# A change to a kernel

A Trainium2 kernel in raw Bass. Each change is traced through the code before it is run; then its result is given, and at the end why.

## The inputs

From the reference program:

~~~python
D_MODEL = 1024
BATCH = 1
SEQ = 256
DEPTH = 2
N_A_LAYERS = DEPTH // 2
N_B_LAYERS = DEPTH - N_A_LAYERS
N_DENSE = (DEPTH + 1) // 2
N_MOE = DEPTH // 2
HGRN_HEADS = 8
HGRN_HEAD_DIM = D_MODEL // HGRN_HEADS
HGRN_CHUNK = 64
NSA_HEADS = 16
NSA_KV_HEADS = 4
NSA_HPG = NSA_HEADS // NSA_KV_HEADS
NSA_HEAD_DIM = D_MODEL // NSA_HEADS
N_BRANCH = 3
CMP_BLOCK = 32
CMP_STRIDE = 16
CMP_HIDDEN = 256
SLC_BLOCK = 64
SLC_TOP = 16
WINDOW = 512
Q_BLOCK = 128
REL_BUCKETS = 32
REL_MAX_DIST = 2048
FFN_DIM = 2816
N_EXPERTS = 8
TOP_K = 2
EXPERT_DIM = 3584
NORM_EPS = 1e-6
NEG_INF = -1e30
FORCE_BONUS = 1e4
kernel_name = "hybrid_hgrn2_nsa_yoco_moe"
_drawn_inputs = setup_inputs
def setup_inputs(seed: int = 0) -> dict:
    key = jax.random.key(seed)
    ks = jax.random.split(key, 32)
    f32 = jnp.float32
    H, dh, G = NSA_HEADS, NSA_HEAD_DIM, NSA_KV_HEADS
    def nrm(k, shape, fan_in):
        return jax.random.normal(k, shape, f32) * fan_in ** -0.5
    def gain(k, shape):
        return 1.0 + 0.02 * jax.random.normal(k, shape, f32)
    return {
        'x': jax.random.normal(ks[0], (BATCH, SEQ, D_MODEL), f32),
        'norm_mix_g': gain(ks[1], (DEPTH, D_MODEL)),
        'norm_ffn_g': gain(ks[2], (DEPTH, D_MODEL)),
        'a_w_in': nrm(ks[3], (N_A_LAYERS, D_MODEL, 4 * D_MODEL), D_MODEL),
        'a_w_out': nrm(ks[4], (N_A_LAYERS, D_MODEL, D_MODEL), D_MODEL),
        'a_onorm_g': gain(ks[5], (N_A_LAYERS, HGRN_HEAD_DIM)),
        'lb_param': 0.1 * jax.random.normal(ks[6], (DEPTH, D_MODEL), f32),
        'kv_norm_g': gain(ks[7], (D_MODEL,)),
        'w_kv': nrm(ks[8], (D_MODEL, N_BRANCH * 2 * G * dh), D_MODEL),
        'k_norm_g': gain(ks[9], (N_BRANCH, dh)),
        'cmp_pos_k': 0.02 * jax.random.normal(ks[10], (CMP_BLOCK, dh), f32),
        'cmp_w1_k': nrm(ks[11], (CMP_BLOCK * dh, CMP_HIDDEN), CMP_BLOCK * dh),
        'cmp_w2_k': nrm(ks[12], (CMP_HIDDEN, dh), CMP_HIDDEN),
        'cmp_pos_v': 0.02 * jax.random.normal(ks[13], (CMP_BLOCK, dh), f32),
        'cmp_w1_v': nrm(ks[14], (CMP_BLOCK * dh, CMP_HIDDEN), CMP_BLOCK * dh),
        'cmp_w2_v': nrm(ks[15], (CMP_HIDDEN, dh), CMP_HIDDEN),
        'b_w_in': nrm(ks[16], (N_B_LAYERS, D_MODEL, H * dh + N_BRANCH * H), D_MODEL),
        'b_w_out': nrm(ks[17], (N_B_LAYERS, H * dh, D_MODEL), H * dh),
        'b_qnorm_g': gain(ks[18], (N_B_LAYERS, dh)),
        'rel_bias': 0.2 * jax.random.normal(ks[19], (REL_BUCKETS, H), f32),
        'ffn_w_gu': nrm(ks[20], (N_DENSE, D_MODEL, 2 * FFN_DIM), D_MODEL),
        'ffn_w_down': nrm(ks[21], (N_DENSE, FFN_DIM, D_MODEL), FFN_DIM),
        'moe_router': nrm(ks[22], (N_MOE, D_MODEL, N_EXPERTS), D_MODEL),
        'moe_w_gu': nrm(ks[23], (N_MOE, N_EXPERTS, D_MODEL, 2 * EXPERT_DIM), D_MODEL),
        'moe_w_down': nrm(ks[24], (N_MOE, N_EXPERTS, EXPERT_DIM, D_MODEL), EXPERT_DIM),
    }
def setup_inputs(seed=0):
    import zlib
    import numpy as np
    out = dict(_drawn_inputs(seed))
    spreads = {}
    factors = {'kv_norm_g': 5.87,
     'k_norm_g': 4.062,
     'cmp_pos_k': 22.76,
     'cmp_pos_v': 35.645,
     'b_qnorm_g': 3.703}
    for name, (base, spread) in spreads.items():
        noise = np.random.default_rng([zlib.crc32(name.encode()), seed]).standard_normal(out[name].shape)
        drawn = base * np.exp(spread * noise) if base else spread * noise
        out[name] = __import__('jax').numpy.asarray(drawn.astype(out[name].dtype))
    for name, factor in factors.items():
        out[name] = (out[name] * factor).astype(out[name].dtype)
    return out
~~~

## The kernel

This version passes the check below. Parts that the changes do not touch are left out, as marked.

~~~python
import math
from contextlib import ExitStack
import numpy as np
import concourse.bass as bass
from concourse import mybir
F32 = mybir.dt.float32
F32R = mybir.dt.float32r
I32 = mybir.dt.int32
U32 = mybir.dt.uint32
ALU = mybir.AluOpType
ACT = mybir.ActivationFunctionType
AX = mybir.AxisListType
P = 128
D = 1024
KC = D // P
T = 256
TT = T // P
BANKS = 8
RING, SLOT = 6, 2048
PAIRS = 3
# ... lines 21 to 26 stand in the diff
HB, G, HP, DH = 16, 4, 4, 64
ORDER = tuple(reversed(range(TT)))
CMP, STRIDE, HID = 32, 16, 256
NCMP = T // STRIDE - 1
# ... lines 31 to 33 left out
E, ED = 8, 3584
# ... lines 35 to 40 left out
WIDE = 1792
# ... lines 42 to 44 left out
PIECE = D // 4
# ... lines 46 to 58 left out
def bucket(dist):
    d = np.maximum(dist, 0)
    exact = BUCKETS // 2
    large = exact + (np.log(np.maximum(d, 1).astype(np.float32) / np.float32(exact))
                     / np.float32(math.log(MAXDIST / exact)) * np.float32(BUCKETS - exact)).astype(np.int32)
    return np.where(d < exact, d, np.minimum(large, BUCKETS - 1))
def constants():
    p = np.arange(P)
    c = {}
    c["ident"] = np.eye(P)
# ... lines 69 to 75 stand in the diff
    c["items"] = np.tile(np.repeat(np.arange(ITEMS), TURNS * E)[None, :], (P, 1))
    c["cand_e"] = np.tile((np.arange(TURNS * E) % E)[None, :], (P, 1))
    c["cand_at"] = np.tile((np.arange(TURNS * E) // E * TILE)[None, :], (P, 1))
    c["own"] = p[:, None] // NCMP == np.arange(HB // 2)[None, :]
    c["seen"] = (p[:, None] + P * np.arange(TT)[None, :]) >= CMP - 1
    return {k: v.astype(np.float32) for k, v in c.items()}
def layout(c):
    at, out = 0, {}
# ... lines 84 to 93 left out
ROW_MIX, ROW_FFN, ROW_KV, ROW_LB = 0, 2 * KC, 4 * KC, 5 * KC
ROW_O, ROW_Q, ROW_K, ROW_POS = 7 * KC, 7 * KC + 1, 7 * KC + 2, 7 * KC + 5
ROWS = ROW_POS + 2 * CMP * DH // P
# ... lines 97 to 100 left out
def job_table():
    used, jobs, turn = [0] * BANKS, {}, [0]
    def job(name, bank=None, among=range(BANKS)):
        if bank is None:
            bank = among[turn[0] % len(among)]
            turn[0] += 1
        jobs[name] = (bank, used[bank])
        used[bank] += 1
    job(("rows", 0), 3)
# ... lines 110 to 138 stand in the diff
    job(("biasw",), 0)
    job(("sum", 1), 7)
    for b in range(4):
        job(("down", b), 4 + b)
    turn[0] = 0
# ... lines 144 to 160 left out
    for tt in ORDER:
# ... lines 162 to 169 left out
    turn[0] = 0
# ... lines 171 to 186 left out
    for b in range(2):
        inner(("y", b), 6 + b)
# ... lines 189 to 195 stand in the diff
        if j:
            names += [("dn", j - 1)]
# ... lines 198 to 210 left out
def trunk(nc, ins, out):
    J, JBASE, JTURN, JPER = job_table()
    HALVES, RAW, RAW_BASE, PAIR, PAIR_BASE = stream_table()
    CPOS, CWIDTH = layout(constants())
    ctx = ExitStack()
    with ctx:
        def sb(name, shape, dt=F32):
            return ctx.enter_context(nc.sbuf_tensor(name, shape, dt))
        def sem(name):
            return ctx.enter_context(nc.semaphore(name))
        ring = sb("ring", [P, RING, SLOT])
        with nc.sbuf_tensor("more", [P, 2 * PAIRS, SLOT], F32) as more:
# ... lines 223 to 225 left out
        with nc.sbuf_tensor("between", [P, 2, KC * T], F32) as between:
            pass
        x_hi = sb("x_hi", [P, KC * T], F32R)
        x_lo = sb("x_lo", [P, KC * T], F32R)
        with nc.sbuf_tensor("silu_g", [P, KC, T], F32) as silu_g:
# ... lines 231 to 233 left out
        xn = sb("xn", [P, KC, T])
        const = sb("const", [P, CWIDTH])
        cols = sb("cols", [P, ROWS])
        rstd = sb("rstd", [P, T])
        eps = sb("eps", [P, 1])
        w_router = sb("w_router", [P, KC, E])
        w_gate = sb("w_gate", [P, KC, 3 * HB])
        x_gain = sb("x_gain", [P, KC])
# ... lines 242 to 247 stand in the diff
        rows_set = ctx.enter_context(nc.semaphore("rows_set"))
        item_rows = nc.dram_tensor("item_rows", (E + 2 * T // TILE, TILE, D), F32, kind="Internal")
        def K(name):
            at, n = CPOS[name]
            return const[:, at:at + n]
        def area(at, *shape, parts=P):
            n = int(np.prod(shape))
            assert at + n <= AR, (at, n)
            v = arena[0:parts, at:at + n]
            if len(shape) == 1:
                return v
            letters = "abcd"[:len(shape)]
            return v.rearrange(f"p ({' '.join(letters)}) -> p {' '.join(letters)}",
                               **{x: s for x, s in zip(letters[1:], shape[1:])})
        x_in = area(0, TT, D)
        rows = area(2048, P)
        x_sq = area(2176, D)
        x_unit = area(3200, TT, D)
        x_ssq, x_rstd = area(5248, TT), area(5250, TT)
        FG = area(0, KC, T)
        BC = area(2048, KC, T)
# ... lines 269 to 283 stand in the diff
        OH = area(2048, 2 * T, parts=BUCKETS + 1)
        biasrow = area(6400, 2 * T, parts=HB)
        OT = xn
# ... lines 287 to 343 left out
        bank_full = [sem(f"bank_full{b}") for b in range(BANKS)]
        bank_free = [sem(f"bank_free{b}") for b in range(BANKS)]
# ... lines 346 to 350 left out
        onehot_loaded, ones_row = sem("onehot_loaded"), sem("ones_row")
# ... lines 352 to 355 left out
        x_hi_ready, x_lo_ready, hid_hi, hid_lo = sem("x_hi_ready"), sem("x_lo_ready"), sem("hid_hi"), sem("hid_lo")
# ... lines 357 to 360 left out
        lb_diff, lb_ready, fgate_ready = sem("lb_diff"), sem("lb_ready"), sem("fgate_ready")
        logf_ready, k_ready, cum_ready = sem("logf_ready"), sem("k_ready"), sem("cum_ready")
# ... lines 363 to 371 stand in the diff
        xkv_ready, shifted, keys_copied, rc_ready = sem("xkv_ready"), sem("shifted"), sem("keys_copied"), sem("rc_ready")
# ... lines 373 to 384 left out
        def free_bank(eng, job):
            b, k = J[job]
            if k:
                eng.wait_ge(bank_free[b], k)
            return b
        def filled(eng, job):
            b, k = J[job]
            eng.wait_ge(bank_full[b], k + 1)
            return b
        def evacuated(eng, job):
            b, k = J[job]
            eng.wait_ge(bank_free[b], k + 1)
# ... lines 397 to 410 left out
        def make_hi(eng, name):
            src = raw_arrived(eng, name)
# ... lines 413 to 416 left out
        def make_lo(eng, name):
# ... lines 418 to 420 left out
        def refill(make, eng, name):
            n = SPLIT.index(name) + PAIRS
            if n < len(SPLIT):
                make(eng, SPLIT[n])
        def refill_after(make, eng, name):
            refill(make, eng, name)
# ... lines 427 to 439 left out
        def chunk_arrived(eng, m, i):
            v, ready, before = chunk_slot(m)
            eng.wait_ge(ready, 16 * (before + m // DEEP + 1) + i * (16 * PER_ITEM // DEEP))
# ... lines 443 to 447 left out
        def item_chunk_used(eng, m, i):
            if m in FILLS:
                b, n = bank_count(FILLS[m], i)
                eng.wait_ge(bank_full[b], n + 1)
            else:
                eng.wait_ge(chunk_used, ALONE.index(m) + 1 + i * len(ALONE))
        def kept(eng, i):
            eng.wait_ge(rows_free, i + 1)
# ... lines 456 to 466 stand in the diff
            if u % 8 == 7:
                filled(eng, ("OT", u // 8))
            else:
                eng.wait_ge(pv_done, u - u // 8 + 1)
        block = ctx.enter_context(nc.Block())
        @block.sync
        def _(sp):
# ... lines 474 to 509 left out
            for n, name in enumerate(HALVES):
# ... lines 511 to 523 left out
                elif kind in ("ga", "up"):
                    at = (FFN if kind == "up" else 0) + 256 * c
# ... lines 526 to 528 left out
                elif kind in ("kv0", "k", "v"):
                    at = 512 * c + (256 if kind == "v" else 0) if kind != "kv0" else 256 * c
# ... lines 531 to 542 left out
            def load_item(i, e, slot_free):
                w_gu = e_gu[bass.ds(e, 1)].rearrange("o (p k) n -> p (o k) n", p=P)
                w_dn = e_down[bass.ds(e, 1)].rearrange("o (j p r) d -> p (o j) (r d)", j=TILES, p=P)
                for m, (kind, j, q) in enumerate(ITEM):
# ... lines 547 to 550 left out
                    else:
                        at = (ED if kind == "up" else 0) + WIDE * j
# ... lines 553 to 576 left out
            sp.wait_ge(stored, 16 * TT)
# ... lines 578 to 583 stand in the diff
                pool.wait_ge(logf_ready, b + 1)
                v = FG[:, 2 * b:2 * b + 2, :]
                pool.tensor_scalar(v, v, -1.0, 1.0, ALU.mult, ALU.add).then_inc(k_ready, 1)
            pool.wait_ge(k_ready, 4)
            for b in range(4):
                v = slice(2 * b, 2 * b + 2)
                pool.wait_ge(exp_km, b + 1)
# ... lines 591 to 604 stand in the diff
                pool.wait_ge(pool_added, s)
                pool.tensor_tensor(xn[:, 0:2, :], xn[:, 0:2, :], xn[:, 2:4, :], ALU.add).then_inc(squares_added, 1)
            evacuated(pool, ("mixA", 3))
# ... lines 608 to 612 left out
            pool.tensor_tensor(w_router[:, :, :], w_router[:, :, :], moe_gain.unsqueeze(2).to_broadcast([P, KC, E]), ALU.mult).then_inc(router_scaled, 1)
            pool.wait_ge(router_scaled, 1)
            mix_gain = cols[:, ROW_MIX + KC:ROW_MIX + 2 * KC]
            pool.tensor_tensor(w_gate[:, :, :], w_gate[:, :, :], mix_gain.unsqueeze(2).to_broadcast([P, KC, 3 * HB]), ALU.mult).then_inc(gate_folded, 1)
# ... lines 617 to 619 left out
            pool.dma_start(scratch.ap().rearrange("p h x -> h p x"),
                           biasrow[:, 0:row].unsqueeze(1).to_broadcast([HB, P, row])).then_inc(rows_out, 16)
# ... lines 622 to 625 left out
            for s in range(2):
                evacuated(pool, ("kv0", s))
                for par in range(2):
                    for gp in range(2):
                        dst = X2[DH * par:DH * par + DH, s, :, :].rearrange("p (j r) t -> p r j t", r=2)[:, gp, :, 0:T - par]
                        src = raw0[DH * gp:DH * gp + DH, 2 * s:2 * s + 2, par:T]
# ... lines 632 to 646 left out
            def link(ins_):
                steps[0] += 1
                ins_.then_inc(pool_step, 1)
                pool.wait_ge(pool_step, steps[0])
# ... lines 651 to 745 left out
        def _(act):
            steps = [0]
            def link(ins_):
                steps[0] += 1
                ins_.then_inc(act_step, 1)
                act.wait_ge(act_step, steps[0])
# ... lines 752 to 774 left out
            def x_hi_of(v):
                act.activation(x_hi[:, v[0]], v[1], ACT.Copy).then_inc(x_hi_ready, 1)
# ... lines 777 to 783 left out
            for c in range(KC):
                act.wait_ge(unit_turned, c // 2 + 1)
                last = act.activation(x_hi[:, T * c:T * c + T], ps[:, 4 + c // 2, T * (c % 2):T * (c % 2) + T], ACT.Copy,
                                      scale=cols[:, ROW_MIX + c:ROW_MIX + c + 1])
# ... lines 788 to 799 left out
            for b in range(4):
                act.wait_ge(fgate_ready, 2 * b + 2)
                act.activation(QM[:, 2 * b:2 * b + 2, :], FG[:, 2 * b:2 * b + 2, :], ACT.Ln).then_inc(logf_ready, 1)
            for b in range(4):
                k = filled(act, ("i", b))
                act.activation(VA[:, :, 256 * b:256 * b + 256], ps[:, k, :].rearrange("p (a n) -> p a n", a=TT), ACT.Copy).then_inc(bank_free[k], 1)
# ... lines 806 to 808 left out
                act.activation(QS[:, v, :], BC[:, v, :], ACT.Exp).then_inc(exp_qs, 1)
                act.wait_ge(mid_ready, b + 1)
                act.activation(KM[:, v, :], QM[:, v, :], ACT.Exp, scale=-1.0).then_inc(exp_km, 1)
                act.wait_ge(exp_km, b + 1)
# ... lines 813 to 863 stand in the diff
            refill_after(make_hi, act, ("mixA", 3))
            square_all()
            for j in range(FFN // 256):
                filled(act, ("ga", j))
                refill(make_hi, act, ("ga", j))
# ... lines 869 to 878 left out
                act.activation(hid[:, j % 2, 0, :], HF[:, j % 2, :], ACT.Copy).then_inc(hid_hi, 1)
# ... lines 880 to 889 left out
            for br in (1, 2):
# ... lines 891 to 903 left out
                act.activation(ksq[br - 1], ps[:, k, :].rearrange("p (j t) -> p j t", j=2), ACT.Ln, bias=eps[:, :],
                               scale=1.0 / DH).then_inc(bank_free[k], 1)
# ... lines 906 to 918 left out
            for b in range(4):
                k = filled(act, ("qsum", b))
                act.activation(qsq[:, 2 * b:2 * b + 2, :], ps[:, k, :].rearrange("p (c t) -> p c t", c=2), ACT.Ln, bias=eps[:, :],
                               scale=1.0 / DH).then_inc(bank_free[k], 1)
# ... lines 923 to 1033 left out
        def _(dve):
            steps = [0]
            def link(ins_):
                steps[0] += 1
                ins_.then_inc(dve_step, 1)
                dve.wait_ge(dve_step, steps[0])
# ... lines 1040 to 1063 left out
            x_pieces = [4]
            def input_lo(x):
                for b in range(4):
                    x_lo_of((slice(512 * b, 512 * b + 512), x[:, 2 * b:2 * b + 2, :].rearrange("p c t -> p (c t)")))
# ... lines 1068 to 1081 left out
            dve.tensor_copy(cols[:, 2 * KC:ROWS], ps[:, k, 2 * KC:ROWS]).then_inc(bank_free[k], 1)
            evacuated(dve, ("rows", 1))
            dve.tensor_sub(lbs[:, 0, :], cols[:, ROW_LB:ROW_LB + KC], cols[:, ROW_LB + KC:ROW_LB + 2 * KC]).then_inc(lb_diff, 1)
            dve.wait_ge(lb_ready, 1)
            link(dve.tensor_scalar(lbs[:, 2, :], lbs[:, 1, :], -1.0, 1.0, ALU.mult, ALU.add))
            for h in range(HEADS_A):
                evacuated(dve, ("f", h // 2))
                dve.tensor_scalar(FG[:, h, :], FG[:, h, :], lbs[:, 2, h:h + 1], lbs[:, 1, h:h + 1], ALU.mult, ALU.add).then_inc(fgate_ready, 1)
# ... lines 1090 to 1094 left out
            per = 2 * NCH
            for b in range(4):
                dve.wait_ge(logf_ready, b + 1)
                for h in (2 * b, 2 * b + 1):
                    dve.tensor_tensor_scan(BC[:, h, :], K("restart"), QM[:, h, :], 0.0, ALU.mult, ALU.add).then_inc(cum_ready, 1)
                dve.wait_ge(cum_ready, 2 * b + 2)
                v = slice(per * b, per * b + per)
# ... lines 1102 to 1110 stand in the diff
                k = filled(dve, ("q", b))
# ... lines 1112 to 1155 stand in the diff
                    v = hT[:, 2 * b:2 * b + 2, :]
                    dve.tensor_tensor(v, v, ps[:, k, :].rearrange("p (c t) -> p c t", c=2), ALU.add).then_inc(bank_free[k], 1)
                    if (name, b) in PAIR and (name, b) != ("mixA", 3):
                        refill(make_lo, dve, (name, b))
                    if name == "mixB" and b == 2:
                        dve.wait_ge(tok_squared, 2)
                        dve.tensor_scalar(tok_part, tok_ssq[:, 0, :], 1.0 / D, EPS, ALU.mult, ALU.add).then_inc(tok_part_ready, 1)
# ... lines 1163 to 1219 left out
            for s in range(2):
                dve.wait_ge(shifted, 16 * 8)
                for g in range(G):
                    src = X2[:, s, g, :]
                    src = bass.AP(src.tensor, src.offset, [src.ap[0], [2, CMP // 2], [STRIDE, NCMP]])
                    at = ROW_POS + s * CMP // 2
# ... lines 1226 to 1344 left out
            link(dve.tensor_tensor_scan(incl, K("ones")[:, 0:TURNS * E], flag, 0.0, ALU.mult, ALU.add))
# ... lines 1346 to 1389 left out
        def _(pe):
            ident, ones, halves = K("ident"), K("ones"), K("halves")
            def mm(o, w, x, start, stop, **kw):
                return pe.matmul(o, w, x, start=start, stop=stop, **kw)
# ... lines 1394 to 1413 left out
            def norm_sum(s):
# ... lines 1415 to 1422 left out
                last.then_inc(bank_full[b], 1)
            def split_product(o, w, x, start, stop, **kw):
                mm(o, w[0], x[0], start, False, **kw)
                mm(o, w[0], x[1], False, False, **kw)
                return mm(o, w[1], x[0], False, stop, **kw)
            def parts(pair, f):
                return [f(v) for v in pair]
            def x_part(c, tokens=slice(0, T)):
# ... lines 1431 to 1436 stand in the diff
                    for m in range(2):
# ... lines 1438 to 1444 stand in the diff
                sweep(w_hi, 0, True, False)
                sweep(w_hi, 1, False, False)
                pe.wait_ge(lo_ready[slot], k + 1)
# ... lines 1448 to 1457 stand in the diff
                last.then_inc(bank_full[b], 1)
            def dense(name):
                for b in range(4):
                    project((name, b), b == 0)
            project(("f", 0), True)
            pe.wait_ge(rows_loaded, 16 * 10)
            pe.wait_ge(const_loaded, 16)
            b = free_bank(pe, ("rows", 1))
            pe.transpose(ps[:, b, 0:ROWS], rows[0:ROWS, :], ident[0:ROWS, 0:ROWS]).then_inc(bank_full[b], 1)
            for b in range(1, 4):
# ... lines 1468 to 1530 stand in the diff
            def down(j):
                pair = pair_ready(pe, ("dn", j))
                pe.wait_ge(hid_lo, j + 1)
                for k in range(2):
                    first, final = j == 0 and k == 0, j == FFN // 256 - 1 and k == 1
                    h = [hid[:, j % 2, part, T * k:T * k + T] for part in range(2)]
                    for m in range(KC):
# ... lines 1538 to 1540 left out
                        if final and m % 2 == 1:
                            last.then_inc(bank_full[b], 1)
# ... lines 1543 to 1602 left out
            def turned(u):
# ... lines 1604 to 1609 left out
                for br in range(2):
                    for s in range(tt + 1):
                        at = P * ((tt + 1) * br + s) + T * (u - turned_with(u))
# ... lines 1613 to 1615 left out
            def values(u):
# ... lines 1617 to 1627 left out
                for br in range(2):
                    for s in range(tt + 1):
                        at = P * ((tt + 1) * br + s)
# ... lines 1631 to 1788 left out
~~~

## The check

Each version is built for the chip and then run in the instruction-level simulator with its race detector on. The run must end, and the outputs must be finite and agree with the reference within bounds. A version can fail by a data race, a semaphore race, a deadlock, NaN or inf, wrong values, a read of memory that it has not written, or a refusal by the build. The simulator fills memory that was never written with NaN and refuses most reads of bytes that still belong to an earlier tile.

## Change 1, to the kernel above

~~~diff
--- before.py
+++ after.py
@@ -21,6 +21,7 @@
 HEADS_A = 8
 CH = 32
 NCH = T // CH
+PER_TILE = NCH // TT
 MID = CH // 2 - 1
 FFN = 2816
 FK = FFN // P
@@ -69,7 +70,7 @@
     c["ones"] = np.ones((P, P))
     c["halves"] = (p[:, None] // DH == p[None, :] // DH)
     c["before"] = (p[:, None] < p[None, :])
-    c["causal"] = (p[:, None] // CH == p[None, :] // CH) & (p[:, None] <= p[None, :])
+    c["causal"] = p[:, None] % CH <= np.arange(CH)[None, :]
     c["restart"] = np.tile(np.arange(T)[None, :] % CH != 0, (P, 1))
     c["slots"] = np.tile(np.arange(TILE)[None, :], (P, 1))
     c["experts"] = np.tile(np.arange(E)[None, :], (P, 1))
@@ -110,29 +111,29 @@
     for b in range(4):
         job(("xT", b))
     turn[0] = 0
-    for name in ("f", "i", "g", "q"):
+    for name in ("f", "i", "q"):
         for b in range(4):
-            job((name, b))
+            job((name, b), among=range(4))
             if (name, b) == ("f", 0):
-                job(("rows", 1))
+                job(("rows", 1), among=range(4))
+            if name == "q" and b % 2 == 0:
+                for tt in range(TT):
+                    job(("KH", tt, b // 2), among=range(4))
+    for a in range(2):
+        for tt in range(TT):
+            for c in range(PER_TILE):
+                if tt * PER_TILE + c < NCH - 1:
+                    job(("U", tt, a, c), 4 + c)
+    for b in range(2):
+        job(("g", b), b)
+    job(("A",), 2)
     for tt in range(TT):
         for a in range(2):
-            job(("A", tt, a))
-    for tt in range(TT):
-        for a in range(2):
-            job(("KH", tt, a))
-    for tt in range(TT):
-        for a in range(2):
-            job(("O", tt, a), a)
-        for c in range(NCH // TT):
-            if tt * NCH // TT + c < NCH - 1:
-                for a in range(2):
-                    job(("U", tt * NCH // TT + c, a), 4 + 2 * (c % 2) + a)
-    turn[0] = 0
+            job(("O", tt, a), (3, 2, 4, 5)[2 * tt + a])
+    for b in range(2, 4):
+        job(("g", b), b - 2)
     for b in range(4):
-        job(("osum", b))
-    for b in range(4):
-        job(("mixA", b))
+        job(("mixA", b), (0, 2, 3, 4)[b])
     for j in range(FFN // 256):
         job(("ga", j), 2 * (j % 2))
         job(("up", j), 2 * (j % 2) + 1)
@@ -189,7 +190,7 @@
     per = [used[b] - base[b] for b in range(BANKS)]
     return jobs, base, turns, per
 def stream_table():
-    names = [(n, b) for n in ("f", "i", "g", "q", "mixA") for b in range(4)]
+    names = [(n, b) for n in ("f", "i", "q", "g", "mixA") for b in range(4)]
     for j in range(FFN // 256 + 1):
         if j < FFN // 256:
             names += [("ga", j), ("up", j)]
@@ -242,6 +243,10 @@
         w2 = sb("w2", [P, 2, 2, 2, DH])
         tb = sb("tb", [BUCKETS + 1, HB])
         AR = 15500
+        with nc.sbuf_tensor("o_hi", [P, KC * T], F32R) as o_hi:
+            with nc.sbuf_tensor("o_gap", [P, KC * T], F32):
+                with nc.sbuf_tensor("o_lo", [P, KC * T], F32R) as o_lo:
+                    pass
         arena = sb("arena", [P, AR])
         ps = ctx.enter_context(nc.psum_tensor("ps", [P, BANKS, 512], F32))
         scratch = nc.dram_tensor("bias_rows", (P, HB, T + P), F32, kind="Internal")
@@ -269,15 +274,20 @@
         QM, KM = area(4096, KC, T), area(6144, KC, T)
         QS, KE = area(8192, KC, T), area(10240, KC, T)
         VA = area(12288, TT, D)
-        GA = silu_g
-        AM = area(0, TT, HEADS_A, P)
-        KH = area(2048, TT, HEADS_A, P)
-        ST = xn[:, :, :].rearrange("p (s a) t -> p s (a t)", s=2).rearrange("p s (h e) -> p s h e", e=P)
-        OA = KE
-        VM = area(4096, P // CH, D)
-        OSQ, ORS = area(0, TT, HEADS_A, P), QM
+        GA = silu_g[:, :, :].rearrange("p (a k) t -> p a (k t)", a=TT)
+        KH = area(0, 2, TT, 4, P)
+        OG = VA
+        OSQ = area(4096, 2 * TT, 4, P)
+        o_ssq, o_rstd = area(6656, TT * HEADS_A), area(6672, TT * HEADS_A)
         dec = area(14336, KC * NCH)
         lbs = area(14336 + KC * NCH, 3, KC)
+        AM = area(14336 + KC * NCH + 3 * KC, TT * HEADS_A, CH)
+        STATE_AT = {(g, 0): None if g < 5 else 2048 + 512 * (g - 5) if g < 7 else 10240 for g in range(1, NCH)}
+        STATE_AT.update({(1, 1): 10752, (2, 1): 3072, (3, 1): 3584, (4, 1): 11264, (5, 1): 11776, (6, 1): 14936, (7, 1): 6144})
+        def state(g, a):
+            if STATE_AT[g, a] is None:
+                return xn[:, 2 * g - 2:2 * g, :].rearrange("p a t -> p (a t)").rearrange("p (h e) -> p h e", e=P)
+            return area(STATE_AT[g, a], 4, P)
         HF = area(0, 2, 512)
         SG = area(1024, 2, 512)
         gate_scaled, up_scaled = area(3000, 2, 512), area(4100, 2, 512)
@@ -363,9 +373,8 @@
         mid_ready, end_ready = sem("mid_ready"), sem("end_ready")
         exp_qm, exp_km, exp_qs, exp_ke, dec_ready = [sem(n) for n in ("exp_qm", "exp_km", "exp_qs", "exp_ke", "dec_ready")]
         km_ready, ke_ready, am_zero = sem("km_ready"), sem("ke_ready"), sem("am_zero")
-        vm_zero, vm_ready = sem("vm_zero"), sem("vm_ready")
-        state_used = sem("state_used")
-        osq_ready, ors_ready, oa_ready = sem("osq_ready"), sem("ors_ready"), sem("oa_ready")
+        osq_ready, ossq_ready, o_rstd_ready = sem("osq_ready"), sem("ossq_ready"), sem("o_rstd_ready")
+        gated, o_turned = sem("gated"), sem("o_turned")
         down_used = sem("down_used")
         rows_out, bias_in, p2_ready = sem("rows_out"), sem("bias_in"), sem("p2_ready")
         keys_zero = sem("keys_zero")
@@ -456,11 +465,6 @@
         def bank_count(name, i):
             b, k = JTURN[name]
             return b, JBASE[b] + k + i * JPER[b]
-        def state_read(eng, c):
-            if (c + 1) % (NCH // TT) == 0:
-                filled(eng, ("O", c // (NCH // TT), 1))
-            else:
-                eng.wait_ge(state_used, sum(x % (NCH // TT) != NCH // TT - 1 for x in range(1, c + 1)))
         CMP_AT = [2 + HB // 2 * ORDER.index(tt) for tt in range(TT)]
         units = [(tt, h) for tt in ORDER for h in range(HB)]
         def pv_release(eng, u):
@@ -578,6 +582,7 @@
         @block.gpsimd
         def _(pool):
             pool.memset(tb[BUCKETS:BUCKETS + 1, :], 1.0).then_inc(ones_row, 1)
+            pool.memset(AM.rearrange("p a c -> p (a c)"), 0.0).then_inc(am_zero, 1)
             pool.wait_ge(ones_row, 1)
             for b in range(4):
                 pool.wait_ge(fgate_ready, 2 * b + 2)
@@ -591,14 +596,6 @@
                 pool.tensor_tensor(KM[:, v, :], KM[:, v, :], FG[:, v, :], ALU.mult).then_inc(km_ready, 1)
                 pool.wait_ge(exp_ke, b + 1)
                 pool.tensor_tensor(KE[:, v, :], KE[:, v, :], FG[:, v, :], ALU.mult).then_inc(ke_ready, 1)
-            pool.wait_ge(km_ready, 4)
-            pool.wait_ge(ke_ready, 4)
-            pool.memset(AM.rearrange("p a b c -> p (a b c)"), 0.0).then_inc(am_zero, 1)
-            for a in range(2):
-                for tt in range(TT):
-                    filled(pool, ("A", tt, a))
-            for c in range(P // CH):
-                pool.memset(VM[:, c, :], 0.0).then_inc(vm_zero, 1)
             def add_squares(s):
                 pool.wait_ge(squared, 4 * s)
                 pool.tensor_tensor(xn[:, 0:4, :], xn[:, 0:4, :], xn[:, 4:8, :], ALU.add).then_inc(pool_added, 1)
@@ -813,51 +810,54 @@
                 act.activation(QM[:, v, :], QM[:, v, :], ACT.Exp).then_inc(exp_qm, 1)
                 act.wait_ge(end_ready, b + 1)
                 act.activation(KE[:, v, :], KE[:, v, :], ACT.Exp).then_inc(exp_ke, 1)
-            ends = BC.rearrange("p h (c w) -> p (h c) w", w=CH)[:, :, CH - 1:CH]
-            act.activation(dec.rearrange("p (n o) -> p n o", o=1), ends, ACT.Exp).then_inc(dec_ready, 1)
-            for b in range(4):
+                if b % 2 == 1:
+                    a = b // 2
+                    ends = BC[:, 4 * a:4 * a + 4, :].rearrange("p h (c w) -> p (h c) w", w=CH)[:, :, CH - 1:CH]
+                    act.activation(dec[:, 4 * NCH * a:4 * NCH * a + 4 * NCH].rearrange("p (n o) -> p n o", o=1), ends, ACT.Exp).then_inc(dec_ready, 1)
+            def keys_out(a):
+                act.wait_ge(ke_ready, 2 * a + 2)
+                for tt in range(TT):
+                    k = filled(act, ("KH", tt, a))
+                    act.activation(KH[:, a, tt, :, :], ps[:, k, :].rearrange("p (h d) -> p h d", h=4), ACT.Copy).then_inc(bank_free[k], 1)
+            def first_state(a):
+                k = filled(act, ("U", 0, a, 0))
+                act.activation(state(1, a), ps[:, k, :].rearrange("p (h e) -> p h e", e=P), ACT.Copy).then_inc(bank_free[k], 1)
+            def gate_out(b):
                 k = filled(act, ("g", b))
-                act.activation(GA[:, 2 * b:2 * b + 2, :], ps[:, k, :].rearrange("p (h t) -> p h t", h=2),
+                act.activation(GA[:, :, 256 * b:256 * b + 256], ps[:, k, :].rearrange("p (a n) -> p a n", a=TT),
                                ACT.Silu).then_inc(bank_free[k], 1)
+            def heads_hi(b):
+                act.wait_ge(o_turned, b + 1)
+                act.activation(o_hi[:, 512 * b:512 * b + 512], ps[:, 6 + b % 2, :], ACT.Copy,
+                               scale=cols[:, ROW_O:ROW_O + 1]).then_inc(x_hi_ready, 1)
+            keys_out(0)
+            for b in range(2):
+                refill(make_hi, act, ("q", b))
+            first_state(0)
+            refill(make_hi, act, ("q", 2))
+            keys_out(1)
+            refill(make_hi, act, ("q", 3))
+            first_state(1)
+            for b in range(2):
+                gate_out(b)
                 refill(make_hi, act, ("g", b))
             act.preload_act_table_set("natural_log_exp_and_others")
-            for b in range(4):
-                refill_after(make_hi, act, ("q", b))
-            act.wait_ge(dec_ready, 1)
-            act.wait_ge(end_ready, 4)
-            for tt in range(TT):
-                for a in range(2):
-                    k = filled(act, ("KH", tt, a))
-                    act.activation(KH[:, tt, 4 * a:4 * a + 4, :], ps[:, k, :].rearrange("p (h d) -> p h d", h=4),
-                                   ACT.Copy).then_inc(bank_free[k], 1)
-            def chunk_values(gc):
-                tt, c = gc // (NCH // TT), gc % (NCH // TT)
-                r = slice(CH * c, CH * c + CH)
-                if tt == 0:
-                    act.wait_ge(vm_zero, c + 1)
-                else:
-                    filled(act, ("U", c, 1))
-                act.activation(VM[r, c, :], VA[r, tt, :], ACT.Copy).then_inc(vm_ready, 1)
-            for b in range(4):
-                evacuated(act, ("i", b))
-            for gc in range(NCH - 1):
-                chunk_values(gc)
             for tt in range(TT):
                 for a in range(2):
                     k = filled(act, ("O", tt, a))
-                    src = ps[:, k, :].rearrange("p (h t) -> p h t", h=4)
-                    act.activation(OSQ[:, tt, 4 * a:4 * a + 4, :], src, ACT.Square).then_inc(osq_ready, 1)
-                    act.activation(OA[:, 4 * a:4 * a + 4, P * tt:P * tt + P], src, ACT.Copy).then_inc(bank_free[k], 1)
-            for b in range(4):
-                k = filled(act, ("osum", b))
-                act.activation(ORS[:, 2 * b:2 * b + 2, :], ps[:, k, :].rearrange("p (h t) -> p h t", h=2), ACT.Ln,
-                               bias=eps[:, :], scale=1.0 / P).then_inc(bank_free[k], 1)
-            for b in range(4):
-                evacuated(act, ("osum", b))
-                act.activation(ORS[:, 2 * b:2 * b + 2, :], ORS[:, 2 * b:2 * b + 2, :], ACT.Exp, scale=-0.5).then_inc(ors_ready, 1)
-            for b in range(4):
-                act.wait_ge(oa_ready, b + 1)
-                x_hi_of((slice(512 * b, 512 * b + 512), OA[:, 2 * b:2 * b + 2, :].rearrange("p c t -> p (c t)")))
+                    act.activation(OSQ[:, 2 * tt + a, :, :], ps[:, k, :].rearrange("p (h e) -> p h e", e=P), ACT.Square).then_inc(osq_ready, 1)
+            act.wait_ge(ossq_ready, 2 * TT)
+            link(act.activation(o_rstd, o_ssq, ACT.Ln, bias=eps[:, :], scale=1.0 / P))
+            act.activation(o_rstd, o_rstd, ACT.Exp, scale=-0.5).then_inc(o_rstd_ready, 1)
+            gate_out(2)
+            refill(make_hi, act, ("g", 2))
+            heads_hi(0)
+            heads_hi(1)
+            gate_out(3)
+            heads_hi(2)
+            heads_hi(3)
+            refill(make_hi, act, ("g", 3))
+            act.preload_act_table_set("natural_log_exp_and_others")
             for b in range(3):
                 refill_after(make_hi, act, ("mixA", b))
             scaled_hi("mixA", ROW_FFN)
@@ -1102,9 +1102,7 @@
                 dve.tensor_sub(qm3[:, v, :], mids[:, v, :], mids[:, v, MID:MID + 1].to_broadcast([P, per, CH])).then_inc(mid_ready, 1)
                 dve.tensor_sub(ke3[:, v, :], mids[:, v, CH - 1:CH].to_broadcast([P, per, CH]), mids[:, v, :]).then_inc(end_ready, 1)
                 refill(make_lo, dve, ("i", b))
-            for b in range(4):
-                refill(make_lo, dve, ("g", b))
-            for b in range(4):
+            def queries_out(b):
                 v = slice(2 * b, 2 * b + 2)
                 dve.wait_ge(exp_qm, b + 1)
                 dve.wait_ge(exp_qs, b + 1)
@@ -1112,44 +1110,68 @@
                 src = ps[:, k, :].rearrange("p (h t) -> p h t", h=2)
                 link(dve.tensor_tensor(QM[:, v, :], QM[:, v, :], src, ALU.mult))
                 dve.tensor_tensor(QS[:, v, :], QS[:, v, :], src, ALU.mult).then_inc(bank_free[k], 1)
+            def states(tt, a):
+                dve.wait_ge(dec_ready, a + 1)
+                for c in range(PER_TILE):
+                    g = PER_TILE * tt + c
+                    if g == 0 or g == NCH - 1:
+                        continue
+                    k = filled(dve, ("U", tt, a, c))
+                    evacuated(dve, ("U", (g - 1) // PER_TILE, a, (g - 1) % PER_TILE))
+                    for n in range(4):
+                        at = (4 * a + n) * NCH + g
+                        last = dve.scalar_tensor_tensor(state(g + 1, a)[:, n, :], state(g, a)[:, n, :], dec[:, at:at + 1],
+                                                        ps[:, k, P * n:P * n + P], ALU.mult, ALU.add)
+                    last.then_inc(bank_free[k], 1)
+            def gated_heads(b):
+                a = b // 2
+                evacuated(dve, ("g", b))
+                for tt in range(TT):
+                    k = filled(dve, ("O", tt, a))
+                    for h in (2 * b, 2 * b + 1):
+                        at = HEADS_A * tt + h
+                        last = dve.scalar_tensor_tensor(OG[:, tt, P * h:P * h + P], ps[:, k, P * (h % 4):P * (h % 4) + P], o_rstd[:, at:at + 1],
+                                                        GA[:, tt, P * h:P * h + P], ALU.mult, ALU.mult)
+                    if b % 2 == 1:
+                        last.then_inc(bank_free[k], 1)
+                    elif tt == TT - 1:
+                        last.then_inc(gated, 1)
+            def heads_lo(b):
+                x_pieces[0] += 1
+                dve.wait_ge(x_hi_ready, x_pieces[0])
+                dve.scalar_tensor_tensor(o_lo[:, 512 * b:512 * b + 512], ps[:, 6 + b % 2, :], cols[:, ROW_O:ROW_O + 1],
+                                         o_hi[:, 512 * b:512 * b + 512].bitcast(F32), ALU.mult, ALU.subtract).then_inc(x_lo_ready, 1)
+            for b in range(2):
+                queries_out(b)
                 refill(make_lo, dve, ("q", b))
+            states(0, 0)
+            queries_out(2)
+            refill(make_lo, dve, ("q", 2))
+            states(1, 0)
+            queries_out(3)
+            refill(make_lo, dve, ("q", 3))
+            states(0, 1)
+            refill(make_lo, dve, ("g", 0))
             dve.wait_ge(am_zero, 1)
-            causal = K("causal").bitcast(I32).unsqueeze(1).to_broadcast([P, 4, P])
-            for tt in range(TT):
-                for a in range(2):
-                    k = filled(dve, ("A", tt, a))
-                    dve.copy_predicated(AM[:, tt, 4 * a:4 * a + 4, :], causal,
-                                        ps[:, k, :].rearrange("p (h t) -> p h t", h=4)).then_inc(bank_free[k], 1)
-            dve.wait_ge(dec_ready, 1)
-            for c in range(NCH - 1):
-                if c >= 1:
-                    for a in range(2):
-                        evacuated(dve, ("U", c - 1, a))
-                if c >= 2:
-                    state_read(dve, c - 1)
-                for h in range(HEADS_A):
-                    if h % 4 == 0:
-                        k = filled(dve, ("U", c, h // 4))
-                    u = ps[:, k, P * (h % 4):P * (h % 4) + P]
-                    new = ST[:, (c + 1) % 2, h, :]
-                    if c == 0:
-                        last = dve.tensor_copy(new, u)
-                    else:
-                        last = dve.scalar_tensor_tensor(new, ST[:, c % 2, h, :], dec[:, h * NCH + c:h * NCH + c + 1], u,
-                                                        ALU.mult, ALU.add)
-                    if h % 4 == 3:
-                        last.then_inc(bank_free[k], 1)
-            for tt in range(TT):
-                for a in range(2):
-                    evacuated(dve, ("O", tt, a))
-            for b in range(4):
-                v = slice(2 * b, 2 * b + 2)
-                link(dve.scalar_tensor_tensor(OA[:, v, :], OA[:, v, :], cols[:, ROW_O:ROW_O + 1], GA[:, v, :], ALU.mult, ALU.mult))
-            for b in range(4):
-                v = slice(2 * b, 2 * b + 2)
-                dve.wait_ge(ors_ready, b + 1)
-                dve.tensor_tensor(OA[:, v, :], OA[:, v, :], ORS[:, v, :], ALU.mult).then_inc(oa_ready, 1)
-            input_lo(OA)
+            k = filled(dve, ("A",))
+            dve.copy_predicated(AM, K("causal").bitcast(I32).unsqueeze(1).to_broadcast([P, TT * HEADS_A, CH]),
+                                ps[:, k, :].rearrange("p (a c) -> p a c", c=CH)).then_inc(bank_free[k], 1)
+            states(1, 1)
+            refill(make_lo, dve, ("g", 1))
+            for n in range(2 * TT):
+                dve.wait_ge(osq_ready, n + 1)
+                dve.reduce_sum(o_ssq[:, 4 * n:4 * n + 4], OSQ[:, n, :, :], AX.X).then_inc(ossq_ready, 1)
+            dve.wait_ge(o_rstd_ready, 1)
+            gated_heads(0)
+            gated_heads(1)
+            refill(make_lo, dve, ("g", 2))
+            gated_heads(2)
+            heads_lo(0)
+            heads_lo(1)
+            gated_heads(3)
+            heads_lo(2)
+            heads_lo(3)
+            refill(make_lo, dve, ("g", 3))
             def residual(name):
                 for b in range(4):
                     k = filled(dve, (name, b))
@@ -1431,6 +1453,7 @@
                 return [v[:, T * c + tokens.start:T * c + tokens.stop] for v in (x_hi, x_lo)]
             x_pieces = [0]
             def project(name, wait_x):
+                x_parts = (o_hi, o_lo) if name[0] == "mixA" else (x_hi, x_lo)
                 slot, k = PAIR[name]
                 b = free_bank(pe, name)
                 def sweep(weights, part, first, final):
@@ -1438,7 +1461,7 @@
                         for c in range(KC):
                             if wait_x and m == 0 and c % 2 == 0 and weights is w_hi:
                                 pe.wait_ge(x_lo_ready if part else x_hi_ready, x_pieces[0] + c // 2 + 1)
-                            last = mm(ps[:, b, T * m:T * m + T], weights[:, slot, 256 * c + P * m:256 * c + P * m + P], x_part(c)[part],
+                            last = mm(ps[:, b, T * m:T * m + T], weights[:, slot, 256 * c + P * m:256 * c + P * m + P], x_parts[part][:, T * c:T * c + T],
                                       first and m == 0 and c == 0, final and m == 1 and c == KC - 1, skip_group_check=True)
                     return last
                 pe.wait_ge(hi_ready[slot], k + 1)
@@ -1448,10 +1471,13 @@
                 sweep(w_lo, 0, False, True).then_inc(bank_full[b], 1)
                 if wait_x:
                     x_pieces[0] += 4
-            def project_tokens(name):
+            def project_tokens(name, between_tiles=()):
                 pair = pair_ready(pe, name)
                 b = free_bank(pe, name)
                 for tt in range(TT):
+                    if tt:
+                        for step in between_tiles:
+                            heads_turned(step)
                     for c in range(KC):
                         w = [v[:, 256 * c:256 * c + 256] for v in pair]
                         last = split_product(ps[:, b, 256 * tt:256 * tt + 256], x_part(c, slice(P * tt, P * tt + P)), w, c == 0, c == KC - 1)
@@ -1468,63 +1494,96 @@
                 project(("f", b), False)
             for b in range(4):
                 project_tokens(("i", b))
-            for name in ("g", "q"):
-                for b in range(4):
-                    project((name, b), False)
-            for b in range(4):
-                evacuated(pe, ("q", b))
-            pe.wait_ge(km_ready, 4)
-            pe.wait_ge(ke_ready, 4)
-            for tt in range(TT):
-                for a in range(2):
-                    b = free_bank(pe, ("A", tt, a))
-                    for n in range(4):
-                        v = (4 * a + n, slice(P * tt, P * tt + P))
-                        last = mm(ps[:, b, P * n:P * n + P], KM[:, v[0], v[1]], QM[:, v[0], v[1]], True, True)
-                    last.then_inc(bank_full[b], 1)
-            for tt in range(TT):
-                for a in range(2):
+            def keys_turned(a):
+                pe.wait_ge(ke_ready, 2 * a + 2)
+                for tt in range(TT):
                     b = free_bank(pe, ("KH", tt, a))
                     for n in range(4):
                         last = pe.transpose(ps[:, b, P * n:P * n + P], KE[:, 4 * a + n, P * tt:P * tt + P], ident)
                     last.then_inc(bank_full[b], 1)
-            for b in range(4):
-                evacuated(pe, ("i", b))
-            per = NCH // TT
+            def updates(tt, a):
+                evacuated(pe, ("KH", tt, a))
+                for b in (2 * a, 2 * a + 1):
+                    evacuated(pe, ("i", b))
+                chunks = [c for c in range(PER_TILE) if PER_TILE * tt + c < NCH - 1]
+                banks = [free_bank(pe, ("U", tt, a, c)) for c in chunks]
+                for n in range(4):
+                    h = 4 * a + n
+                    for c, b in zip(chunks, banks):
+                        r = slice(CH * c, CH * c + CH)
+                        last = mm(ps[:, b, P * n:P * n + P], KH[r, a, tt, n, :], VA[r, tt, P * h:P * h + P], True, True)
+                        if n == 3:
+                            last.then_inc(bank_full[b], 1)
+            def chunk_scores():
+                for b in range(4):
+                    evacuated(pe, ("q", b))
+                pe.wait_ge(km_ready, 4)
+                b = free_bank(pe, ("A",))
+                for tt in range(TT):
+                    for h in range(HEADS_A):
+                        at = CH * (HEADS_A * tt + h)
+                        for c in range(PER_TILE):
+                            v = slice(P * tt + CH * c, P * tt + CH * c + CH)
+                            last = mm(ps[CH * c:CH * c + CH, b, at:at + CH], KM[:, h, v], QM[:, h, v], True, True)
+                last.then_inc(bank_full[b], 1)
+            def chunk_values(tt, a):
+                b = free_bank(pe, ("O", tt, a))
+                for n in range(4):
+                    h = 4 * a + n
+                    for c in range(PER_TILE):
+                        r = slice(CH * c, CH * c + CH)
+                        mm(ps[r, b, P * n:P * n + P], AM[r, HEADS_A * tt + h, :], VA[r, tt, P * h:P * h + P], n == 0, False, skip_group_check=True)
+            def state_values(tt, a):
+                b = J[("O", tt, a)][0]
+                chunks = [c for c in range(PER_TILE) if PER_TILE * tt + c]
+                for c in chunks:
+                    evacuated(pe, ("U", (PER_TILE * tt + c - 1) // PER_TILE, a, (c - 1) % PER_TILE))
+                for n in range(4):
+                    h = 4 * a + n
+                    for c in chunks:
+                        g = PER_TILE * tt + c
+                        last = mm(ps[CH * c:CH * c + CH, b, P * n:P * n + P], QS[:, h, CH * g:CH * g + CH], state(g, a)[:, n, :], False, n == 3,
+                                  skip_group_check=True)
+                last.then_inc(bank_full[b], 1)
+            def heads_turned(b):
+                if b >= 2:
+                    pe.wait_ge(x_lo_ready, 4 + b - 1)
+                if b % 2 == 0:
+                    pe.wait_ge(gated, b // 2 + 1)
+                else:
+                    for tt in range(TT):
+                        evacuated(pe, ("O", tt, b // 2))
+                for n in range(2):
+                    h = 2 * b + n
+                    for tt in range(TT):
+                        last = pe.transpose(ps[:, 6 + b % 2, T * n + P * tt:T * n + P * tt + P], OG[:, tt, P * h:P * h + P], ident)
+                last.then_inc(o_turned, 1)
+            project(("q", 0), False)
+            keys_turned(0)
+            project(("q", 1), False)
+            updates(0, 0)
+            project(("q", 2), False)
+            updates(1, 0)
+            keys_turned(1)
+            project(("q", 3), False)
+            updates(0, 1)
+            project_tokens(("g", 0))
+            chunk_scores()
+            updates(1, 1)
+            project_tokens(("g", 1))
+            evacuated(pe, ("A",))
             for tt in range(TT):
                 for a in range(2):
-                    evacuated(pe, ("A", tt, a))
-                    evacuated(pe, ("KH", tt, a))
-                banks = [free_bank(pe, ("O", tt, a)) for a in range(2)]
-                for h in range(HEADS_A):
-                    mm(ps[:, banks[h // 4], P * (h % 4):P * (h % 4) + P], VA[:, tt, P * h:P * h + P], AM[:, tt, h, :],
-                       h % 4 == 0, False, skip_group_check=True)
-                for c in range(per):
-                    gc = tt * per + c
-                    if gc < NCH - 1:
-                        pe.wait_ge(vm_ready, gc + 1)
-                        for a in range(2):
-                            b = free_bank(pe, ("U", gc, a))
-                            for n in range(4):
-                                h = 4 * a + n
-                                last = mm(ps[:, b, P * n:P * n + P], KH[:, tt, h, :], VM[:, c, P * h:P * h + P], True, True)
-                            last.then_inc(bank_full[b], 1)
-                    if gc >= 1:
-                        for a in range(2):
-                            evacuated(pe, ("U", gc - 1, a))
-                        for h in range(HEADS_A):
-                            b = banks[h // 4]
-                            at = P * (h % 4) + CH * c
-                            last = mm(ps[:, b, at:at + CH], ST[:, gc % 2, h, :], QS[:, h, CH * gc:CH * gc + CH], False,
-                                      c == per - 1, skip_group_check=True)
-                            if c == per - 1 and h % 4 == 3:
-                                last.then_inc(bank_full[b], 1)
-                        if c < per - 1:
-                            last.then_inc(state_used, 1)
-            for b4 in range(4):
-                pe.wait_ge(osq_ready, 4)
-                b = free_bank(pe, ("osum", b4))
-                mm(ps[:, b, :].rearrange("p (h a t) -> p h a t", h=2, a=TT), ones, OSQ.rearrange("p a h t -> p h a t")[:, 2 * b4:2 * b4 + 2], True, True).then_inc(bank_full[b], 1)
+                    chunk_values(tt, a)
+            for tt in range(TT):
+                for a in range(2):
+                    state_values(tt, a)
+            project_tokens(("g", 2))
+            evacuated(pe, ("U", 1, 1, 2))
+            evacuated(pe, ("U", 0, 1, 3))
+            project_tokens(("g", 3), (0, 1))
+            heads_turned(2)
+            heads_turned(3)
             dense("mixA")
             pe.wait_ge(small_loaded, 16 * 8)
             pe.wait_ge(ones_row, 1)
~~~

### Trace

1. The hunks in order.
- Constants: `PER_TILE` = 8 // 2 = 4; `causal` becomes [128, 32], `p % 32 <= col`.
- `job_table`: f, i, q, KH on banks 0 to 3; `("U", tt, a, c)` on 4 + c; g on 0, 1, 0, 1; one `("A",)` on 2; O on 3, 2, 4, 5; mixA on 0, 2, 3, 4; osum removed.
- `stream_table`: q before g.
- `o_hi`, `o_gap`, `o_lo` are allocated and released just before `arena`.
- Areas: token-major `GA`; `KH` at 0; `OG = VA`; `OSQ` at 4096; `o_ssq`, `o_rstd` at 6656, 6672; `AM` at 14424; `state(g, a)`.
- Semaphores: `ossq_ready`, `o_rstd_ready`, `gated`, `o_turned` new; `vm_*`, `state_used`, `ors_ready`, `oa_ready` gone.
- Pool: early `AM` memset; `VM` memsets and their waits removed.
- ACT: `dec` in halves, `keys_out`, `first_state`, `gate_out`, `heads_hi`.
- DVE: `queries_out`, `states`, `gated_heads`, `heads_lo`.
- PE: mixA reads `o_hi`/`o_lo`; `updates`, `chunk_scores`, `chunk_values`, `state_values`, `heads_turned`.

2. Bank order. The among-jobs take turns f0 (0), rows 1 (1), f1 to f3, i0 to i3, q0, KH00, KH10, q1, q2, KH01, KH11, q3. PE issues q0, `keys_turned(0)`, q1, q2, `keys_turned(1)`, q3: the same. The U table runs a outer, tt inner, and PE issues `updates` (0,0), (1,0), (0,1), (1,1). Bank 2 holds A, O(0,1), mixA1; bank 0 holds g0, g2, mixA0. Each matches issue order.

3. Space and aliasing. `AM` spans 14424 to 14936; state (6,1) spans 14936 to 15448, below `AR` = 15500. The three released tensors lie where `arena` begins: `o_hi` over floats 0 to 2048 (`FG`/`KH`), `o_lo` over 4096 to 6144 (`QM`/`OSQ`). Does `heads_hi(0)` overwrite live `KH`? It waits on `o_turned`, raised by a transpose issued after all `updates`; the Trainium skill, "TensorE: Matmul & The Clock Gate", states that matmuls complete in program order. `heads_lo` follows `dve.wait_ge(o_rstd_ready, 1)`, which follows `act.wait_ge(ossq_ready, 2 * TT)`, so `OSQ` is spent. Each `o_hi`/`o_lo` piece is written under its own name before mixA's `x_hi_ready`/`x_lo_ready` waits at 4 + c // 2 + 1.

4. `KH` over `FG`. `KH[:, 0]` covers heads 0 to 3 of `FG`; `keys_out(0)` waits `ke_ready` ≥ 2. Pool's `KM` multiplies for b = 0, 1 signal `km_ready` only, but they precede the `KE` multiplies on the same partitions, and `filled` comes through PE.

5. State slots. States (1..4, 0) fill `xn` chunks 0 to 7. (5,0) and (6,0) cover `BC` heads 0 to 3, written after `dec_ready` ≥ 1, and after `queries_out(0..1)` waited `exp_qs`; the DVE subtractions on them were waited through `exp_qm` and `ke_ready`. (7,0) at 10240 and (1,1) at 10752 cover `KE` heads 0 to 3, read by `keys_turned(0)` before the U matmuls that release the writers. (2,1), (3,1) cover `BC` heads 4 to 7, after `dec_ready` ≥ 2. (4,1), (5,1) cover `KE` heads 4 to 7, after `keys_turned(1)`. (7,1) at 6144 covers `KM` heads 0, 1; `states(1, 1)` follows `filled(dve, ("A",))`, so `chunk_scores` is done. The chain g to g + 1 waits `evacuated(dve, ("U", ...))` on the producer's increment; g = 1 waits on ACT's `first_state`.

6. `o_ssq` at 6656 lies in `KM` head 2, dead after A. `OSQ` overwrites `QM` after `filled(act, O)`, later than A. Index n = 2tt + a gives columns 4n to 4n + 4 = `HEADS_A * tt + h`, which `gated_heads` reads. Closed.

7. `updates`. Chunk c uses `KH[r]`, `VA[r]` on partitions 32c, one row tile each, and each goes to its own bank 4 + c. Start flags clear bits only; nothing accumulates.

8. `chunk_scores`. Contraction over 128 partitions, output on `ps[32c:32c+32, 2, at:at+32]`: column tiles, 16 × 32 = 512 columns, every element written. The mask `p % 32 <= col` is s ≤ t inside the chunk. `AM` zeros come from `am_zero`, waited by DVE.

9. `chunk_values`. `mm(ps[r, b, P*n:P*n+P], AM[r, ...], VA[r, tt, ...])`: for c = 0..3 the operands start at partition 32c and the output too, so four different row tiles, tile (32c, 32c), write one bank back to back with no wait. Is that a bank conflict? The Trainium skill, "PSUM — Partial Sum Buffer", quotes AWS that different row tiles cannot use the same bank at once and that software must synchronise them; its measured error is for one bank × quadrant. Here the four outputs fall in four quadrants, and each quadrant always gets the same row tile within `chunk_values`. At the boundary, `state_values` writes the same quadrants with a full 128-row tile; for O(1,1) three other jobs lie between, and semaphore waits on U precede each `state_values`, though these are already met. The stricter wording is broken, the measured one is not. This stays open as the main risk.

10. Accumulation. `n == 0` sets the start flag once per quadrant; n = 1..3 find clear bits and overwrite; `state_values` adds. Chunk g = 0 gets no state term, as before.

11. O banks. ACT's `Square` reads finish before `osq_ready`, leading to `o_rstd_ready`, then DVE reads. `gated_heads(1)` frees O(0,0), O(1,0); `gated_heads(3)` frees O(0,1), O(1,1): one increment each. `OG` overwrites `VA` after all O jobs are filled. Each `scalar_tensor_tensor` has one PSUM tensor input.

12. Banks 6, 7 for `heads_turned`, outside the job table. Before the first use PE waits `evacuated(pe, ("U", 1, 1, 2))` (bank 6, last U) and `("U", 0, 1, 3)` (bank 7, last U). For b = 2 it waits `x_lo_ready` ≥ 5, the increment of `heads_lo(0)`; b = 3 waits 6. `heads_lo(b)` waits `x_hi_ready` ≥ 5 + b, so ACT and DVE never read the bank together. For b = 0, `gated` rises on the last of four DVE writes; b = 1 waits both O evacuations. mixA waits `x_lo_ready` up to 8, so later users of banks 6, 7 come after.

13. Deadlock. g3 on bank 1 needs `gate_out(1)`: early. Inside g3, `heads_turned(0)` and `(1)` need `gated_heads(0)`, `(1)`, which need only g0, g1 and `o_rstd_ready`. ACT runs `gate_out(2)`, `heads_hi(0)`, `heads_hi(1)`, `gate_out(3)`; DVE runs `gated_heads(2)`, `heads_lo(0..1)`, `gated_heads(3)`. No cycle. With `PAIRS` = 3, refill after q_b makes g(b − 1): g0 after q1, g1 after q2, g2 after q3, g3 after g0, mixA0 after g1. DVE's `refill(("g", 0))` precedes the A wait, and PE issues g0 before `chunk_scores`. `states(0,1)` needs `first_state(1)`, reached after `keys_out(1)`. The bodies of `make_hi` and `make_lo` are left out.

14. Weighing. Counts, banks and aliases close on printed lines. The riskiest new access is the four row tiles of `chunk_values` in one bank, held apart only by `ps[r, b, ...]` placing each in its own quadrant; next is the alias of `o_hi` over `KH`, closed by `act.wait_ge(o_turned, b + 1)`. A pass is forecast, with a PSUM race as the likeliest failure.

Verdict before the run: it passes the check (chance of passing: 57 in 100).

### Result

The version failed with a data race.

~~~text
RaceCondition: Serialization hazard (Pool instruction with Q7 core 0 writing SBUF partitions 32-47 then Pool instruction with Q7 core 2 writing SBUF partitions 32-47): the earlier instruction is Pool instruction #5 and engine Pool is only synchronized with Pool instructions through #4 when the current instruction issues; two Q7 cores both reading, or both writing, the same 16 SBUF partitions at the same time can corrupt data and hang the Pool engine (seen on trn2 hardware). Make the Pool engine wait for the earlier instruction's completion before it issues the current one.
Earlier instruction:
I-1153 :  PL Memset out=[dt.float32@tb_set+512:[[16, 1], [1, 16]]] mode=Const constant=1065353216  update:S[ones_row]++1
Current instruction:
I-1154 :  PL Memset out=[dt.float32@arena_set+14424:[[15500, 128], [1, 512]]] mode=Const constant=0  update:S[am_zero]++1
~~~

## Trying a fix

The message pairs two Pool memsets. The earlier, #5, increments `ones_row`: it fills `tb[BUCKETS:BUCKETS + 1, :]`, whose operand starts at partition 32, so Q7 core 0 serves partitions 32-47. The current one increments `am_zero`: `AM` has 128 partitions from partition 0, so core 2 serves 32-47. Change 1 put the `AM` memset between the `tb` memset and `pool.wait_ge(ones_row, 1)`. Pool is therefore synchronized only through #4 when the second memset issues, and both cores may write those partitions together, although the addresses differ. With both memsets kept on Pool and their operands unchanged, a repair must wait for the first one's completion before the second issues. The existing wait does this if the `AM` memset follows it; putting that memset first would leave the same pair unordered. The printed `FG` operations that follow also start at partition 0, so their core mapping agrees with `AM`.

~~~diff
--- before.py
+++ after.py
@@ -583,6 +583,6 @@
         def _(pool):
             pool.memset(tb[BUCKETS:BUCKETS + 1, :], 1.0).then_inc(ones_row, 1)
+            pool.wait_ge(ones_row, 1)
             pool.memset(AM.rearrange("p a c -> p (a c)"), 0.0).then_inc(am_zero, 1)
-            pool.wait_ge(ones_row, 1)
             for b in range(4):
                 pool.wait_ge(fgate_ready, 2 * b + 2)
~~~

Pool now issues the `AM` memset only after `ones_row` reaches 1, which the `tb` memset raises on completion, so the reported pair cannot overlap. No semaphore count or address changes, and `am_zero` still rises before any work that depends on DVE, so no cycle is added. The remaining risk is a fault further on that this early stop hid: the bank sharing of `chunk_values` and `state_values`, or one of the many `arena` aliases. Those close on the printed lines, so a pass is somewhat likelier than not. Chance of passing: 68 in 100.

The patched version passed the check.

The run confirms that completion of the `tb` memset before the `AM` memset issues is enough for the check; the patched version was not run on a chip. The patch cures the fault by swapping two lines and adds no wait. It gives up only the overlap of those two memsets, and the rest of change 1 stays. The pass covers the version as a whole, and no other hunk was tested alone. The attempt said that the bank sharing of `chunk_values` and `state_values` closes on the printed lines. It does not: step 9 left it open, because AWS's wording about row tiles in one bank is broken and only the measured rule, for one bank × quadrant, is kept.

## Why change 1 failed

Program order on Pool does not order the Q7 cores against each other: two cores must not both write, or both read, the same 16 partitions at once, even at different addresses. The message gives this rule, and the Trainium skill, "GPSIMD Engine Reference", states that consecutive Pool instructions are no barrier between cores.

Before the change, `pool.wait_ge(ones_row, 1)` directly followed the first memset and protected it. On trn2, whether the cores meet depends on timing.

The trace in hindsight. Step 1 listed "Pool: early `AM` memset", but no step looked at its neighbours on Pool. Step 8 checked only the consumer: "`AM` zeros come from `am_zero`, waited by DVE." The hunk showed the warning sign: the new line separates the `tb` memset from a wait by Pool on its own semaphore, and the operands of the two memsets start at different partitions.

Step 4 also relied on Pool order, but soundly. Each core finishes its share of one instruction before it starts the next, so a completed `KE` multiply implies a completed `KM` multiply before it. The patched version keeps those lines as they are.

Steps 9 and 14 ranked the row tiles of `chunk_values` first. The patched version has them unchanged, so the check does not object to them; they were not run on a chip. Step 9 also said that the waits on U before each `state_values` are already met. The code does not guarantee this for the last one: `("U", 1, 1, 2)` is released by `states(1, 1)`, and no earlier wait of PE covers that release. This has no part in the failure.

To carry over. When a change adds or moves a Pool compute instruction, or moves or removes a wait between two of them, check each pair that no completion wait separates, adjacent or not. Count the Q7 cores from the start partition of each operand, and see whether two different cores serve the same 16 partitions. An operand of a single partition away from 0 is easy to miss.
